# A change to a kernel

A Trainium2 kernel in Tile for eight cores. Each change is traced through the code before it is run; then its result is given, and at the end why.

## The inputs

From the reference program:

~~~python
D_MODEL = 2048
BATCH = 1
SEQ = 256
DEPTH = 1
CHUNK = 64
N_MEM = 256
MIX_WIDTH = D_MODEL
CONV_CH = MIX_WIDTH // 2
CONV_WIDTH = 31
SGU_CH = MIX_WIDTH - CONV_CH
SGU_GROUPS = 8
SGU_GROUP_DIM = SGU_CH // SGU_GROUPS
GMLP_CHUNK = 128
XA_HEADS = 4
XA_HEAD_DIM = D_MODEL // XA_HEADS
D_FF = 5632
MACARON_SCALE = 0.5
RMS_EPS = 1e-6
LN_EPS = 1e-5
kernel_name = "hybrid_conformer_conv_gmlp_macaron"
_drawn_inputs = setup_float32
def setup_float32(seed: int = 0) -> dict:
    key = jax.random.key(0)
    ks = jax.random.split(key, 32)
    L, D, F = DEPTH, D_MODEL, D_FF
    def nrm(k, shape, fan_in):
        return jax.random.normal(k, shape, jnp.float32) * (fan_in ** -0.5)
    def gain(k, shape):
        return 1.0 + 0.05 * jax.random.normal(k, shape, jnp.float32)
    def bias(k, shape, s=0.02):
        return s * jax.random.normal(k, shape, jnp.float32)
    return {
        "x": jax.random.normal(ks[0], (BATCH, SEQ, D), jnp.float32),
        "mem": jax.random.normal(ks[1], (BATCH, N_MEM, D), jnp.float32),
        "ffn1_norm": gain(ks[2], (L, D)),
        "ffn1_w_in": nrm(ks[3], (L, D, 2 * F), D),
        "ffn1_w_out": nrm(ks[4], (L, F, D), F),
        "mix_norm": gain(ks[5], (L, D)),
        "w_mix_in": nrm(ks[6], (L, D, 2 * CONV_CH + 2 * SGU_CH), D),
        "conv_w": nrm(ks[7], (L, CONV_WIDTH, CONV_CH), CONV_WIDTH),
        "conv_b": bias(ks[8], (L, CONV_CH)),
        "conv_ln_g": gain(ks[9], (L, CONV_CH)),
        "conv_ln_b": bias(ks[10], (L, CONV_CH)),
        "sgu_ln_g": gain(ks[11], (L, SGU_CH)),
        "sgu_ln_b": bias(ks[12], (L, SGU_CH)),
        "sgu_w": nrm(ks[13], (L, SGU_GROUPS, GMLP_CHUNK, GMLP_CHUNK), GMLP_CHUNK),
        "sgu_b": 1.0 + 0.1 * jax.random.normal(ks[14], (L, SGU_GROUPS, GMLP_CHUNK), jnp.float32),
        "out_norm_conv": gain(ks[15], (L, CONV_CH)),
        "out_norm_sgu": gain(ks[16], (L, SGU_CH)),
        "w_mix_out": nrm(ks[17], (L, MIX_WIDTH, D), MIX_WIDTH),
        "xattn_norm": gain(ks[18], (L, D)),
        "mem_norm": gain(ks[19], (L, D)),
        "w_q": nrm(ks[20], (L, D, D), D),
        "w_kv": nrm(ks[21], (L, D, 2 * D), D),
        "w_o": nrm(ks[22], (L, D, D), D),
        "ffn2_norm": gain(ks[23], (L, D)),
        "ffn2_w_in": nrm(ks[24], (L, D, 2 * F), D),
        "ffn2_w_out": nrm(ks[25], (L, F, D), F),
        "final_norm": gain(ks[26], (D,)),
    }
def setup_float32(seed=0):
    import zlib
    import numpy as np
    out = dict(_drawn_inputs(seed))
    spreads = {}
    factors = {'conv_b': 2.772,
     'conv_ln_b': 5.714,
     'sgu_ln_g': 3.541,
     'sgu_ln_b': 8.0,
     'xattn_norm': 8.0,
     'mem_norm': 8.0,
     'ffn2_norm': 3.941}
    for name, (base, spread) in spreads.items():
        noise = np.random.default_rng([zlib.crc32(name.encode()), seed]).standard_normal(out[name].shape)
        drawn = base * np.exp(spread * noise) if base else spread * noise
        out[name] = __import__('jax').numpy.asarray(drawn.astype(out[name].dtype))
    for name, factor in factors.items():
        out[name] = (out[name] * factor).astype(out[name].dtype)
    return out
def setup_inputs():
    return {k: jnp.asarray(v).astype(jnp.bfloat16) for k, v in setup_float32(0).items()}
~~~

## The kernel

This version passes the check below. Parts that the changes do not touch are left out, as marked.

~~~python
from contextlib import ExitStack, contextmanager
import concourse.bass as bass
import concourse.tile as tile
from concourse import mybir
from concourse.masks import make_identity
BF = mybir.dt.bfloat16
H = mybir.dt.float16
F32 = mybir.dt.float32
I32 = mybir.dt.int32
ALU = mybir.AluOpType
ACTF = mybir.ActivationFunctionType
AX = mybir.AxisListType
GROUPS = [list(range(8))]
ALL8 = ("core_a", "core_b", "hbm")
D = 2048
KT = 16
# ... lines 17 to 19 left out
def input_shard_spec():
    v = (None, ALL8)
    return {
# ... lines 23 to 35 left out
        "sgu_b": (None, ALL8, None),
        "out_norm_conv": v,
        "out_norm_sgu": v,
        "w_mix_out": (None, None, ALL8),
        "w_q": (None, None, ("core_a", "core_b")),
# ... lines 41 to 48 stand in the diff
        lat, pe, tmin = next(g)
        live.append([max(lat, tmin), prio, pe, g])
    t = 0.0
    while live:
        now = [x for x in live if x[0] <= t + 0.05]
# ... lines 54 to 60 stand in the diff
            x[0], x[2] = max(t + lat, tmin), pe
        except StopIteration:
            live.remove(x)
def kernel(tc, ins, outs):
    nc = tc.nc
    V, A, G, T, S = nc.vector, nc.scalar, nc.gpsimd, nc.tensor, nc.sync
    ET = mybir.EngineType
    pid_s = S.partition_id()
    pid_v = V.partition_id()
    with ExitStack() as es:
        es.enter_context(nc.allow_non_contiguous_dma(reason="small vectors"))
        const = es.enter_context(tc.tile_pool(name="const", bufs=1))
        wpool = es.enter_context(tc.tile_pool(name="wpool", bufs=1))
        act = es.enter_context(tc.tile_pool(name="act", bufs=1))
        work = es.enter_context(tc.tile_pool(name="work", bufs=2))
        psA = es.enter_context(tc.tile_pool(name="psA", bufs=5, space=bass.MemoryType.PSUM))
        psB = es.enter_context(tc.tile_pool(name="psB", bufs=3, space=bass.MemoryType.PSUM))
# ... lines 78 to 92 stand in the diff
        S.dma_start(out=vec1[:], in_=ins["ffn1_norm"][0, :].rearrange("(k p) -> k p", p=128))
        xn_t = act.tile([128, 2, D], BF, name="xn", tag="natA")
        xn = [xn_t[:, 0, :], xn_t[:, 1, :]]
        load(xn[0], ins["x"][0, 0:128, :])
        idf = const.tile([128, 128], F32, name="idf")
        make_identity(nc, idf[:])
        idb = const.tile([128, 128], BF, name="idb")
        V.tensor_copy(out=idb[:], in_=idf[:])
        idh = const.tile([128, 128], H, name="idh")
        V.tensor_copy(out=idh[:], in_=idf[:])
        onesf = const.tile([128, 128], F32, name="onesf")
        V.memset(onesf[:], 1.0)
        onesb = const.tile([128, 128], BF, name="onesb")
# ... lines 106 to 108 left out
        vecs = const.tile([64, 128], BF, name="vecs")
        V.memset(vecs[:], 0.0)
        apad = const.tile([128, 30 + 256], H, name="apad")
        V.memset(apad[:, 0:30], 0.0)
        sel = const.tile([128, 64], F32, name="sel")
        V.tensor_copy(out=sel[:], in_=idf[:, bass.ds((pid_v % 2) * 64, 64)])
# ... lines 115 to 118 left out
        def ffn_loads(pre, w_in, w_out):
            wv = w_in[0].rearrange("(k p) f -> p k f", p=128)
            win, wout, todo = [], [], []
            def one_in(gu, c0, cn, off, kc):
                if len(win) <= kc:
                    win.append(wpool.tile([128, 8, 1408], BF, name=f"{pre}win{kc}", tag=f"win{kc}"))
                load(
                    win[kc][:, :, off : off + cn],
                    wv[:, kc * 8 : kc * 8 + 8, bass.ds(pid_s * FPC + (gu * 5632 + c0), cn)],
                )
            def one_out(k):
                kp = 128 if k < 5 else 64
                t = wpool.tile([128, D], BF, name=f"{pre}wout{k}", tag=f"wout{k}")
                if k == 5:
                    G.memset(t[64:128, :], 0.0)
                load(t[:kp, :], w_out[0, F0[k] : F0[k] + kp, :])
                wout.append(t)
            for (gu, c0, cn), off in zip(SEG, OFF):
                for kc in range(2):
                    todo.append(lambda gu=gu, c0=c0, cn=cn, off=off, kc=kc: one_in(gu, c0, cn, off, kc))
            for k in range(6):
                todo.append(lambda k=k: one_out(k))
            return win, wout, todo
        win1, wout1, todo = ffn_loads("f1", ins["ffn1_w_in"], ins["ffn1_w_out"])
        todo[0]()
        todo[1]()
        load(xn[1], ins["x"][0, 128:256, :])
# ... lines 146 to 148 left out
        for h in range(2):
            t = const.tile([128, 256], BF, name=f"xso{h}")
            S.dma_start(out=t[:], in_=ins["x"][0, h * 128 : (h + 1) * 128, bass.ds(pid_s * 256, 256)])
            xs_own.append(t)
        wmi = wpool.tile([128, KT, 4, 128], BF, name="wmi")
        wmiv = ins["w_mix_in"][0].rearrange("(k p) f -> p k f", p=128)
# ... lines 155 to 190 stand in the diff
            return vT[:, row[nm] + i : row[nm] + i + 1]
        def rpow(out, ss, scale, eps, n=1):
# ... lines 193 to 210 stand in the diff
            A.activation(jk[:], src, ACTF.Square, accum_out=ss[:])
            rpow(r, ss[:], 1.0 / D, RMS_EPS)
        ex, sem = {}, {}
        cur = [None]
        @contextmanager
        def phase(stream, bufs):
            for nm, (shape, tag) in bufs.items():
                ex[nm] = act.tile(shape, H, name=nm, tag=tag)
            with tc.collective(
                replica_groups=GROUPS, shared_outs=[ex[n][:] for n in bufs], sems=len(bufs), stream=stream
            ) as c:
# ... lines 222 to 235 stand in the diff
        def off_g(f):
            return f * 128 if f < 2 else 640 + (f - 2) * 128
        def off_u(f):
            return 256 + f * 128 if f < 2 else 1024 + (f - 2) * 128
        def new_hid():
            hid = work.tile([128, 6, 128], H, name="hid")
            V.memset(hid[64:128, 5, :], 0.0)
            return hid
        def hid_evac(hid, f, gp, up, Rb):
            n = 128 if f < 5 else 64
            g = work.tile([128, 128], F32, name="ff_g", tag="w512", bufs=8)
            V.tensor_tensor(g[:n, :], gp, Rb[:n, :], ALU.mult)
            u = work.tile([128, 128], F32, name="ff_u", tag="w512", bufs=8)
            V.tensor_tensor(u[:n, :], up, Rb[:n, :], ALU.mult)
            th = work.tile([128, 128], F32, name="ff_th", tag="w512", bufs=8)
            A.activation(th[:n, :], g[:n, :], ACTF.Tanh, scale=0.5)
            V.tensor_tensor(u[:n, :], g[:n, :], u[:n, :], ALU.mult)
            V.scalar_tensor_tensor(hid[:n, f, :], th[:n, :], 1.0, u[:n, :], ALU.add, ALU.mult)
        def ffn_tile(win, xk, Rb, hid, f):
            ps = psA.tile([128, 2, 128], F32, name="ffps", tag="a")
            if f < 5:
                in_mm(win, xk, ps[:, 0, :], off_g(f))
                in_mm(win, xk, ps[:, 1, :], off_u(f))
                hid_evac(hid, f, ps[:, 0, :], ps[:, 1, :], Rb)
            else:
                in_mm(win, xk, ps[:, 0, :], 512)
                hid_evac(hid, f, ps[64:128, 0, :], ps[0:64, 0, :], Rb)
        def out_T(wout, hid, send, q):
            ps = psA.tile([128, 4, 128], F32, name="fops", tag="a")
            for c in range(4):
# ... lines 266 to 277 stand in the diff
            V.tensor_tensor(t1[:], r[:, 0:4, :], r[:, 4:8, :], ALU.add)
            t2 = work.tile([128, 2, 256], H, name="s8b", tag="w1k", bufs=5)
            V.tensor_tensor(t2[:], t1[:, 0:2, :], t1[:, 2:4, :], ALU.add)
            t3 = work.tile([128, 256], F32, name="s8c", tag="w1k", bufs=5)
            V.tensor_tensor(t3[:], t2[:, 0, :], t2[:, 1, :], ALU.add)
            return t3
        def x_pay(x, gname):
            pay = work.tile([128, 258], H, name="xpay", tag="pay", bufs=3)
            sq = work.tile([128, 2, 128], BF, name="xsq", tag="w512", bufs=8)
            A.activation(sq[:], x[:], ACTF.Square)
            for c in range(2):
                V.tensor_scalar(pay[:, c * 128 : c * 128 + 128], x[:, c, :], gcol(gname, c), None, ALU.mult)
            return pay, sq
        def x_send(pay, sq, nm):
# ... lines 292 to 299 stand in the diff
            V.tensor_reduce(out=st[:], in_=v, axis=AX.X, op=ALU.add)
            return st
        def bcast_rows(cols, n):
            dg = work.tile([128, 2, 128], F32, name="bdg", tag="w1k", bufs=5)
            for i in range(n):
                V.tensor_scalar(dg[:, i, :], idf[:], cols[:, i : i + 1], None, ALU.mult)
            ps = psB.tile([128, 2, 128], F32, name="bps", tag="s")
            T.matmul(ps[:, 0:n, :], onesf[:], dg[:, 0:n, :], start=True, stop=True)
            return ps
        def recv_x(nm):
            st = recv_stat(nm, 256, 1)
            r = work.tile([128, 1], F32, name="rx")
            rpow(r[:], st[:], 1.0 / D, RMS_EPS)
            e = ex[nm]
# ... lines 314 to 316 left out
        def rb_of(r):
            ps = bcast_rows(r, 1)
            Rb = work.tile([128, 128], F32, name="Rb")
            A.copy(Rb[:], ps[:, 0, :])
            return Rb
        x1, x2, x3, x3n, Rx, hid1, xres = {}, {}, {}, {}, {}, {}, {}
        xT = act.tile([128, KT, 256], H, name="xT", tag="xT")
        g1T = const.tile([128, 16], F32, name="g1T")
        gch = const.tile([128, 1], F32, name="gch")
        diag = const.tile([128, 31, 128], BF, name="diag")
# ... lines 327 to 333 stand in the diff
            r0 = 0
            for nm, src, n in [
                ("mem", ins["mem_norm"][0, :], 16),
                ("mix", ins["mix_norm"][0, :], 2),
                ("xattn", ins["xattn_norm"][0, :], 2),
                ("ffn2", ins["ffn2_norm"][0, :], 2),
                ("gconv", ins["out_norm_conv"][0, :], 1),
                ("gsgu", ins["out_norm_sgu"][0, :], 1),
            ]:
                G.dma_start(out=vecs[r0 : r0 + n, :], in_=src.rearrange("(k p) -> k p", p=128))
                row[nm] = r0
                r0 += n
            G.dma_start(out=vecs[r0 : r0 + 31, :], in_=ins["conv_w"][0, :, :])
            row["convw"] = r0
            def bload(nm, src, n):
                t = const.tile([128, n], BF, name=nm)
                G.dma_start(out=t[:], in_=src.partition_broadcast(128))
                w[nm] = t
            w["sw"] = const.tile([128, 128], BF, name="sw")
            G.dma_start(out=w["sw"][:], in_=ins["sgu_w"][0, 0, :, :])
            for nm, src in [("cb", ins["conv_b"][:, :]), ("sb", ins["sgu_b"][0, :, :])]:
                w[nm] = const.tile([128, 128], BF, name=nm)
                G.memset(w[nm][:], 0.0)
                G.dma_start(out=w[nm][0:1, :], in_=src)
            bload("clg", ins["conv_ln_g"][0, :], 128)
            bload("clb", ins["conv_ln_b"][0, :], 128)
            bload("slg", ins["sgu_ln_g"][0, :], 128)
            bload("slb", ins["sgu_ln_b"][0, :], 128)
            bload("gfin", ins["final_norm"][:], 256)
        def late_consts():
            pv = psB.tile([128, 64], BF, name="pv", tag="s")
# ... lines 365 to 371 left out
        def residuals():
            for h in range(2):
                pt = psB.tile([128, 2, 128], BF, name="xrp", tag="s")
# ... lines 375 to 382 left out
        def ffn1():
            yield (0, 0.3, 0)
            pv1 = psB.tile([128, 16], BF, name="pv1", tag="s")
            T.transpose(pv1[:], vec1[:], idb[0:16, 0:16])
            V.tensor_copy(out=g1T[:], in_=pv1[:])
            rr = work.tile([128, 2], F32, name="xrr")
            for h in range(2):
                hid1[h] = new_hid()
            ps = {}
            def gates(h, fs):
                for f in fs:
                    ps[h, f] = psA.tile([128, 2, 128], F32, name="ffps", tag="a")
                    in_mm(win1, xk1(h), ps[h, f][:, 0, :], off_g(f))
            def ups(h, fs):
                for f in fs:
                    in_mm(win1, xk1(h), ps[h, f][:, 1, :], off_u(f))
                    hid_evac(hid1[h], f, ps[h, f][:, 0, :], ps[h, f][:, 1, :], Rx[h])
            transpose_g(xn[0], g1T, xT, 0)
            row_ss(xn[0], rr[:, 0:1])
            gates(0, (0, 1))
            transpose_g(xn[1], g1T, xT, 1)
            row_ss(xn[1], rr[:, 1:2])
            small_loads()
            gates(1, (0, 1))
            for h in range(2):
                Rx[h] = rb_of(rr[:, h : h + 1])
            ups(0, (0, 1))
            ups(1, (0, 1))
            gates(0, (2, 3, 4))
            for h in range(2):
                ffn_tile(win1, xk1(h), Rx[h], hid1[h], 5)
            late_consts()
            ups(0, (2, 3, 4))
            diags(0, 31)
            for h, f in ((1, 2), (1, 3), (1, 4)):
# ... lines 418 to 428 stand in the diff
        def chain(h, ready):
            yield (0, 0, ready)
            t3 = sum8(f"rs1_{h}")
            x = act.tile([128, 2, 128], F32, name=f"x1_{h}", tag=f"x{h}", bufs=2)
            V.scalar_tensor_tensor(x[:].rearrange("p c t -> p (c t)"), t3[:], 0.25, xres[h][:].rearrange("p c t -> p (c t)"), ALU.mult, ALU.add)
            x1[h] = x
            pay, sq = x_pay(x, "mix")
            yield (2.2, 0.1, 0)
            x_send(pay, sq, f"e2_{h}")
            yield (HOP + 0.8, 2.1, 0)
            xk, r = recv_x(f"e2_{h}")
            pg = psA.tile([128, 2, 128], F32, name="mig", tag="a")
            for b in (1, 0):
                for k in range(KT):
                    T.matmul(pg[:, b, :], wmi[:, k, b, :], xk(k), start=(k == 0), stop=(k == KT - 1))
            Rb = rb_of(r)
            t = work.tile([128, 2, 128], F32, name="mi_t", tag="w1k", bufs=5)
            V.tensor_tensor(t[:], pg[:], Rb[:].unsqueeze(1).to_broadcast([128, 2, 128]), ALU.mult)
            th = work.tile([128, 128], F32, name="mi_th", tag="w512", bufs=8)
            A.activation(th[:], t[:, 1, :], ACTF.Tanh, scale=0.5)
            V.scalar_tensor_tensor(apad[:, 30 + h * 128 : 30 + h * 128 + 128], th[:], 1.0, t[:, 0, :], ALU.add, ALU.mult)
            yield (0, 2.1, 0)
            pu = psA.tile([128, 2, 128], F32, name="miu", tag="a")
            for k in range(KT):
                T.matmul(pu[:, 0, :], xk(k), wmi[:, k, 3, :], start=(k == 0), stop=(k == KT - 1))
            for k in range(KT):
                T.matmul(pu[:, 1, :], wmi[:, k, 2, :], xk(k), start=(k == 0), stop=(k == KT - 1))
            st = work.tile([128, 4], F32, name="mi_st")
            vs = work.tile([128, 128], F32, name="mi_vs")
            A.activation(vs[:], pu[:, 0, :], ACTF.Gelu, scale=r[:], accum_out=st[:, 2:3])
            jk = work.tile([128, 128], F32, name="mi_jk", tag="w512", bufs=8)
            A.activation(jk[:], vs[:], ACTF.Square, accum_out=st[:, 3:4])
            us = work.tile([128, 128], F32, name="mi_us")
            V.tensor_tensor(us[:], pu[:, 1, :], Rb[:], ALU.mult)
            A.activation(us[:], us[:], ACTF.Gelu)
            yield (0.1, 2.1, 0)
            pc = psB.tile([128, 128], F32, name="cps", tag="s")
            T.matmul(pc[:], onesb[:], w["cb"][:], start=True, stop=False)
            for k in range(31):
                T.matmul(pc[:], apad[:, h * 128 + k : h * 128 + k + 128], diag[:, k, :], start=False, stop=(k == 30))
# ... lines 469 to 476 stand in the diff
            V.tensor_scalar(mv[:].rearrange("p a b -> p (a b)"), s4[:], 1.0 / 1024, None, ALU.mult)
            mu = mv[:, :, 0]
            var = work.tile([128, 2], F32, name="mm_var")
            V.tensor_tensor(var[:], mu, mu, ALU.mult)
            V.tensor_tensor(var[:], mv[:, :, 1], var[:], ALU.subtract)
            rs = work.tile([128, 2], F32, name="mm_rs")
            rpow(rs[:], var[:], 1.0, LN_EPS, 2)
            pay = work.tile([128, 260], H, name="ypay", tag="pay", bufs=3)
            vn = work.tile([128, 128], F32, name="mm_vn", tag="w512", bufs=8)
            V.tensor_scalar(vn[:], vs[:], mv[:, 1, 0:1], rs[:, 1:2], ALU.subtract, ALU.mult)
            V.tensor_tensor(vn[:], vn[:], w["slg"][:], ALU.mult)
            vb = work.tile([128, 128], H, name="mm_vb", tag="w512", bufs=8)
            V.tensor_tensor(vb[:], vn[:], w["slb"][:], ALU.add)
            yield (1.9, 0.2, 0)
            pm = psB.tile([128, 128], F32, name="mmps", tag="s")
            T.matmul(pm[:], onesb[:], w["sb"][:], start=True, stop=False)
            T.matmul(pm[:], vb[:], swT[:], start=False, stop=True)
            yb = work.tile([128, 128], F32, name="mm_yb", tag="w512", bufs=8)
            V.tensor_tensor(yb[:], pm[:], us[:], ALU.mult)
            sq = work.tile([128, 128], BF, name="mm_sq", tag="w512", bufs=8)
            A.activation(sq[:], yb[:], ACTF.Square)
            V.tensor_scalar(pay[:, 128:256], yb[:], gcol("gsgu", 0), None, ALU.mult)
            sst = work.tile([128, 2], F32, name="mm_ss")
            z = work.tile([128, 128], F32, name="mm_z", tag="w512", bufs=8)
            V.tensor_scalar(z[:], cs[:], mv[:, 0, 0:1], rs[:, 0:1], ALU.subtract, ALU.mult)
            V.tensor_tensor(z[:], z[:], w["clg"][:], ALU.mult)
            V.tensor_tensor(z[:], z[:], w["clb"][:], ALU.add)
            th = work.tile([128, 128], F32, name="mm_th", tag="w512", bufs=8)
            A.activation(th[:], z[:], ACTF.Tanh, scale=0.5)
            y2 = work.tile([128, 128], H, name="mm_y2", tag="w512", bufs=8)
            V.scalar_tensor_tensor(y2[:], th[:], 1.0, z[:], ALU.add, ALU.mult)
            jk = work.tile([128, 128], F32, name="mi_jk", tag="w512", bufs=8)
            A.activation(jk[:], y2[:], ACTF.Square, scale=0.5, accum_out=sst[:, 0:1])
            yield (1.6, 0.2, 0)
            pss = psB.tile([128, 1], F32, name="ssps", tag="s")
            T.matmul(pss[:], sq[:], onesb[:, 0:1], start=True, stop=True)
            pt = psB.tile([128, 128], H, name="mmpt", tag="s")
# ... lines 514 to 521 stand in the diff
            r = work.tile([128, 2], F32, name="mo_r")
            rpow(r[:], st[:], 1.0 / 1024, RMS_EPS, 2)
            ps = psA.tile([128, 2, 2, 128], F32, name="mops", tag="a")
# ... lines 525 to 531 stand in the diff
            t = work.tile([128, 2, 2, 128], F32, name="mo_t", tag="w2k")
            for c in range(2):
                V.tensor_tensor(t[:, c, :, :], ps[:, c, :, :], Rb[:], ALU.mult)
            x = act.tile([128, 2, 128], F32, name=f"x2_{h}", tag=f"x{h}", bufs=2)
            V.tensor_tensor(x[:], t[:, :, 0, :], t[:, :, 1, :], ALU.add)
            V.tensor_tensor(x[:], x[:], x1[h][:], ALU.add)
            x2[h] = x
            pay, sq = x_pay(x, "xattn")
            yield (2.6, 0.1, 0)
            x_send(pay, sq, f"e5_{h}")
            yield (HOP + 0.5, 2.2, 0)
            nm = f"e5_{h}"
            e = ex[nm]
            xq = work.tile([128, KT, 64], H, name="xq", tag="w2k")
            src = e[:, :, 0:256].rearrange("p r (j t) -> p r j t", j=2)
            for j in range(2):
                V.tensor_copy(out=xq[:].rearrange("p (r j) t -> p r j t", j=2)[:, :, j, :], in_=src[:, :, j, bass.ds((pid_v % 2) * 64, 64)])
            st = recv_stat(nm, 256, 1)
            psq = psA.tile([128, 4, 64], F32, name="atq", tag="a")
# ... lines 551 to 557 stand in the diff
            V.tensor_copy(out=qT[:], in_=psq[:])
            r = work.tile([64, 1], F32, name="at_r")
            rpow(r[:], ps1[:], 512.0 / D, 512.0 * RMS_EPS)
            yield (0.5, 0.4, 0)
            if "kown" not in w:
                w["kown"] = True
                h2 = (pid_v // 2) * 2
                V.tensor_copy(out=kown[:].rearrange("p (a b) m -> p a (b m)", a=2), in_=ex["ek"][:, bass.ds(h2, 2), :])
            pss = psB.tile([64, 256], F32, name="atps", tag="s")
            for dt in range(4):
                T.matmul(pss[:], qT[:, dt, :], kown[:, dt, :], start=(dt == 0), stop=(dt == 3))
# ... lines 569 to 571 left out
            V.tensor_scalar(nb[:], mx[:], r[:], -1.0, ALU.mult, ALU.mult)
            ee = work.tile([64, 256], F32, name="at_e", tag="w1k", bufs=5)
            sm = work.tile([64, 1], F32, name="at_sm")
            A.activation(ee[:], pss[:], ACTF.Exp, bias=nb[:], scale=r[:], accum_out=sm[:])
            rc = work.tile([64, 1], F32, name="at_rc")
            V.reciprocal(out=rc[:], in_=sm[:])
            P = work.tile([64, 256], H, name="at_P", tag="w512", bufs=8)
            V.tensor_scalar(P[:], ee[:], rc[:], None, ALU.mult)
            yield (2.2, 0.2, 0)
            pt = psB.tile([128, 2, 64], H, name="atpt", tag="s")
# ... lines 582 to 589 stand in the diff
            e = ex[f"e6_{h}"][:].rearrange("p (hh tq) (mt t) -> p hh tq mt t", tq=2, mt=2)
            ps = psA.tile([128, 2, 128], F32, name="aops", tag="a")
            for c in range(2):
                i = 0
                for hh in range(4):
                    for mt in range(2):
                        T.matmul(ps[:, c, :], Bt[:, hh * 2 + mt, c * 128 : c * 128 + 128], e[:, hh, :, mt, :], start=(i == 0), stop=(i == 7))
                        i += 1
            x = act.tile([128, 2, 128], F32, name=f"x3_{h}", tag=f"x{h}", bufs=2)
            V.tensor_tensor(x[:], ps[:], x2[h][:], ALU.add)
            x3[h] = x
            pay, sq = x_pay(x, "ffn2")
            yield (1.0, 0.2, 0)
            x_send(pay, sq, f"e7_{h}")
            pt = psB.tile([128, 2, 128], F32, name="x3p", tag="s")
            for c in range(2):
                T.transpose(pt[:, c, :], x[:, c, :], idf[:])
            t = act.tile([128, 256], F32, name=f"x3n_{h}")
            A.copy(t[:], pt[:].rearrange("p c t -> p (c t)"))
            x3n[h] = t
            yield (HOP + 0.3, 0.1, 0)
            xk, r = recv_x(f"e7_{h}")
            hid = new_hid()
            for f in (0, 1, 5, 2, 3, 4):
                yield (0, 2.1 if f < 5 else 1.1, 0)
                if f == 0:
                    Rb2 = rb_of(r)
                ffn_tile(win2, xk, Rb2, hid, f)
            if h == 0:
                while not w.get("inB"):
# ... lines 620 to 630 stand in the diff
            V.scalar_tensor_tensor(x4[:], t3[:], 0.25, x3n[h][:], ALU.mult, ALU.add)
            pay = work.tile([128, 258], H, name="fpay", tag="pay", bufs=3)
            jk = work.tile([128, 256], BF, name="fjk", tag="w512", bufs=8)
# ... lines 634 to 641 stand in the diff
            rpow(r[:], st[:], 1.0 / D, RMS_EPS)
            o = work.tile([128, 8, 256], BF, name="fo", tag="big")
            V.tensor_scalar(o[:], ex[f"e9_{h}"][:, :, 0:256], r[:], None, ALU.mult)
            S.dma_start(out=outs[0][0, h * 128 : (h + 1) * 128, :], in_=o[:].rearrange("p r c -> p (r c)"))
        def kv_mm(wk_, ps, dt):
# ... lines 647 to 672 stand in the diff
                yield (1.0, 1.0, 0)
            vall = ex["ev"][:].rearrange("p r (d m) -> p r d m", d=2)
            for hh in range(4):
                ps = psA.tile([128, 2, 256], F32, name="Bps", tag="a")
                for mt in range(2):
                    i = 0
                    for R in (2 * hh, 2 * hh + 1):
                        for dt in range(2):
                            T.matmul(ps[:, mt, :], vall[:, R, dt, mt * 128 : mt * 128 + 128], w["wo"][:, R * 2 + dt, :], start=(i == 0), stop=(i == 3))
                            i += 1
                A.copy(Bt[:, hh * 2 : hh * 2 + 2, :], ps[:])
# ... lines 684 to 707 stand in the diff
                "rs1_1": ([128, 8, 256], "s1"),
                "e2_0": ([128, 8, 258], "s2"),
                "e2_1": ([128, 8, 258], "s3"),
                "e3_0": ([128, 8, 8], "t0"),
                "e4_0": ([128, 8, 260], "s4"),
                "e3_1": ([128, 8, 8], "t1"),
            }),
            ("kv", {"ek": ([128, 8, 512], "natA"), "ev": ([128, 8, 512], "xT")}),
            ("p2", {
                "e5_0": ([128, 8, 258], "s5"),
                "e4_1": ([128, 8, 260], "s0"),
                "e6_0": ([128, 8, 128], "u0"),
                "e5_1": ([128, 8, 258], "s1"),
                "e7_0": ([128, 8, 258], "s2"),
                "e6_1": ([128, 8, 128], "u1"),
                "e7_1": ([128, 8, 258], "s3"),
            }),
# ... lines 725 to 732 left out
        def ensure(nm):
            while nm not in ex:
                if open_ctx:
                    open_ctx.pop().__exit__(None, None, None)
                stream, bufs = SCHED.pop(0)
                c = phase(stream, bufs)
                c.__enter__()
# ... lines 740 to 749 stand in the diff
~~~

## The check

Each version is built for the chip and then run in the instruction-level simulator with its race detector on. The run must end, and the outputs must be finite and agree with the reference within bounds. A version can fail by a data race, a semaphore race, a deadlock, NaN or inf, wrong values, a read of memory that it has not written, or a refusal by the build. The simulator fills memory that was never written with NaN and refuses most reads of bytes that still belong to an earlier tile. Tile gives a tile its slot at its first write; tiles of one tag take their slots in the order in which the code first writes them, while other ready work may be reordered; a deadlock over slots is found when the kernel is built.

## Change 1, to the kernel above

~~~diff
--- before.py
+++ after.py
@@ -41,8 +41,25 @@
         "w_o": (None, None, ALL8),
     }
 HOP, HOP3, HOP6 = 3.6, 2.0, 2.6
-DEPTH2 = 2
-T0 = 10.0
+BEHIND = {
+    "rs1_0": 3,
+    "rs1_1": 0,
+    "e2_0": 3,
+    "e2_1": 2,
+    "e3_0": 2,
+    "e3_1": 0,
+    "e4_0": 4,
+    "ek": 0,
+    "ev": 0,
+    "e5_0": 2,
+    "e4_1": 1,
+    "e6_0": 1,
+    "e5_1": 1,
+    "e7_0": 1,
+    "e6_1": 1,
+    "e7_1": 20,
+}
+T0, TK, TV = 10.0, 17.0, 21.0
 def run_steps(threads):
     live = []
     for prio, g in threads:
@@ -54,7 +71,7 @@
         if not now:
             t = min(x[0] for x in live)
             continue
-        x = min(now, key=lambda z: (z[1], z[0]))
+        x = min(now, key=lambda z: (0 if z[2] < 0.25 else z[1], z[0]))
         t += x[2]
         try:
             lat, pe, tmin = next(x[3])
@@ -78,15 +95,17 @@
         loads = []
         depth = [3]
         queue = []
+        gate = [None]
+        def after(i, on, why):
+            tc.add_manual_dep(
+                i.ins, on.ins.name, mybir.DependencyInfo(mybir.DependencyClass.Sync, mybir.DependencyReason.DATA), reason=why
+            )
         def load(out, in_):
             i = S.dma_start(out=out, in_=in_)
-            if len(loads) >= depth[0]:
-                tc.add_manual_dep(
-                    i.ins,
-                    loads[-depth[0]].ins.name,
-                    mybir.DependencyInfo(mybir.DependencyClass.Sync, mybir.DependencyReason.DATA),
-                    reason="pace loads",
-                )
+            if gate[0] is not None:
+                after(i, gate[0], "behind a send")
+            elif len(loads) >= depth[0]:
+                after(i, loads[-depth[0]], "pace loads")
             loads.append(i)
             return i
         vec1 = const.tile([16, 128], BF, name="vec1")
@@ -155,36 +174,34 @@
         for b in (1, 0, 2, 3):
             load(wmi[:, :, b, :], wmiv[:, :, bass.ds(pid_s * 128 + b * 1024, 128)])
         wkvv = ins["w_kv"][0].rearrange("(k p) f -> p k f", p=128)
-        def load_mem():
-            t = act.tile([128, 2, D], BF, name="memn", tag="natA")
-            for h in range(2):
-                load(t[:, h, :], ins["mem"][0, h * 128 : (h + 1) * 128, :])
-            return [t[:, 0, :], t[:, 1, :]]
-        def load_16(v, tag, nm):
-            t = wpool.tile([128, KT, 256], BF, name=nm, tag=tag)
+        def get(nm, shape, tag, dt=BF):
+            if nm not in w:
+                w[nm] = wpool.tile(shape, dt, name=nm, tag=tag)
+            return w[nm]
+        def q_mem(h):
+            if "memn" not in w:
+                w["memn"] = act.tile([128, 2, D], BF, name="memn", tag="natA")
+            load(w["memn"][:, h, :], ins["mem"][0, h * 128 : (h + 1) * 128, :])
+        def q_16(nm, tag, v, c):
+            load(get(nm, [128, KT, 256], tag)[:, c * 8 : c * 8 + 8, :], v[:, c * 8 : c * 8 + 8, :])
+        def q_mo(b):
+            v = ins["w_mix_out"][0].rearrange("(k p) f -> p k f", p=128)
+            load(get(f"wmo{b}", [128, 8, 256], f"wout{4+b}")[:], v[:, b * 8 : b * 8 + 8, :])
+        def q_q(c):
+            wqv = ins["w_q"][0].rearrange("(k p) f -> p k f", p=128)
+            load(get(f"wq{c}", [128, 4, 512], f"wout{c}")[:], wqv[:, c * 4 : c * 4 + 4, :])
+        wov = ins["w_o"][0].rearrange("(k p) f -> p k f", p=128)
+        w = {}
+        def two(fn, *a):
             for c in range(2):
-                load(t[:, c * 8 : c * 8 + 8, :], v[:, c * 8 : c * 8 + 8, :])
-            return t
-        def load_kv(b):
-            return load_16(wkvv[:, :, bass.ds(pid_s * 256 + b * 2048, 256)], f"wk{b}", f"wkv{b}")
-        def load_wo():
-            return load_16(ins["w_o"][0].rearrange("(k p) f -> p k f", p=128), "wk0", "wo")
-        def load_mo():
-            v = ins["w_mix_out"][0].rearrange("(k p) f -> p k f", p=128)
-            r = []
-            for b in range(2):
-                t = wpool.tile([128, 8, 256], BF, name=f"wmo{b}", tag=f"wout{4+b}")
-                load(t[:], v[:, b * 8 : b * 8 + 8, :])
-                r.append(t)
-            return r
-        def load_q():
-            wqv = ins["w_q"][0].rearrange("(k p) f -> p k f", p=128)
-            r = []
-            for c in range(4):
-                t = wpool.tile([128, 4, 512], BF, name=f"wq{c}", tag=f"wout{c}")
-                load(t[:], wqv[:, c * 4 : c * 4 + 4, :])
-                r.append(t)
-            return r
+                queue.append(lambda c=c: fn(*a, c))
+        two(q_mem)
+        two(q_16, "wk", "wk0", wkvv[:, :, bass.ds(pid_s * 256, 256)])
+        two(q_16, "wv", "wk1", wkvv[:, :, bass.ds(pid_s * 256 + 2048, 256)])
+        two(q_mo)
+        for c in range(4):
+            queue.append(lambda c=c: q_q(c))
+        two(q_16, "wo", "wk0", wov)
         vT = const.tile([128, 64], F32, name="vT")
         row = {}
         def gcol(nm, i):
@@ -193,18 +210,20 @@
             p = ss.shape[0]
             V.tensor_scalar(out, ss, scale, eps, ALU.mult, ALU.add)
             G.tensor_tensor(out, out, mhalf[0:p, 0:n], ALU.pow)
+        def transpose_q(src, gT, dst, h, q):
+            pt = psB.tile([128, 4, 128], BF, name="npt", tag="s")
+            for j in range(4):
+                T.transpose(pt[:, j, :], src[:, (q * 4 + j) * 128 : (q * 4 + j + 1) * 128], idb[:])
+            if q % 2 == 0:
+                gb = gT[:, q * 4 : q * 4 + 4].unsqueeze(2).to_broadcast([128, 4, 128])
+                V.tensor_tensor(dst[:, q * 4 : q * 4 + 4, h * 128 : (h + 1) * 128], pt[:], gb, ALU.mult)
+            else:
+                for j in range(4):
+                    k = q * 4 + j
+                    A.activation(dst[:, k, h * 128 : (h + 1) * 128], pt[:, j, :], ACTF.Copy, scale=gT[:, k : k + 1])
         def transpose_g(src, gT, dst, h):
             for q in range(4):
-                pt = psB.tile([128, 4, 128], BF, name="npt", tag="s")
-                for j in range(4):
-                    T.transpose(pt[:, j, :], src[:, (q * 4 + j) * 128 : (q * 4 + j + 1) * 128], idb[:])
-                if q % 2 == 0:
-                    gb = gT[:, q * 4 : q * 4 + 4].unsqueeze(2).to_broadcast([128, 4, 128])
-                    V.tensor_tensor(dst[:, q * 4 : q * 4 + 4, h * 128 : (h + 1) * 128], pt[:], gb, ALU.mult)
-                else:
-                    for j in range(4):
-                        k = q * 4 + j
-                        A.activation(dst[:, k, h * 128 : (h + 1) * 128], pt[:, j, :], ACTF.Copy, scale=gT[:, k : k + 1])
+                transpose_q(src, gT, dst, h, q)
         def row_ss(src, r):
             jk = work.tile([128, D], BF, name="nxs", tag="big")
             ss = work.tile([128, 1], F32, name="nss")
@@ -222,14 +241,19 @@
                 sem.update(zip(bufs, c.sems))
                 cur[0] = c
                 yield
-        def gather(nm, src):
+        def send(nm, src, last, pattern):
             ensure(nm)
-            inc = cur[0].remote_dma_broadcast_einops(ex[nm][:].bitcast(I32), src.bitcast(I32), remote_sem=sem[nm], repeat="R p f -> S p R f")
+            inc = cur[0].remote_dma_broadcast_einops(ex[nm][:].bitcast(I32), src.bitcast(I32), remote_sem=sem[nm], **pattern)
             cur[0].wait_inc(sem[nm], inc, acquire=[ex[nm][:]])
-        def a2a(nm, src):
-            ensure(nm)
-            inc = cur[0].remote_dma_broadcast_einops(ex[nm][:].bitcast(I32), src.bitcast(I32), remote_sem=sem[nm], rearrange="R p S f -> S p R f")
-            cur[0].wait_inc(sem[nm], inc, acquire=[ex[nm][:]])
+            gate[0] = last
+            for _ in range(BEHIND.get(nm, 0)):
+                if queue:
+                    queue.pop(0)()
+            gate[0] = None
+        def gather(nm, src, last):
+            send(nm, src, last, {"repeat": "R p f -> S p R f"})
+        def a2a(nm, src, last):
+            send(nm, src, last, {"rearrange": "R p S f -> S p R f"})
         def in_mm(win, xk, ps, off):
             for k in range(KT):
                 T.matmul(ps, win[k // 8][:, k % 8, off : off + 128], xk(k), start=(k == 0), stop=(k == KT - 1))
@@ -266,12 +290,12 @@
                 ct = q * 4 + c
                 for k in range(6):
                     T.matmul(ps[:, c, :], wout[k][:, ct * 128 : ct * 128 + 128], hid[:, k, :], start=(k == 0), stop=(k == 5))
-            A.copy(send[:, q * 4 : q * 4 + 4, :], ps[:])
+            return A.copy(send[:, q * 4 : q * 4 + 4, :], ps[:])
         def out_N(wout, hid, send, q):
             ps = psA.tile([128, 512], F32, name="fops2", tag="a")
             for k in range(6):
                 T.matmul(ps[:], hid[:, k, :], wout[k][:, q * 512 : q * 512 + 512], start=(k == 0), stop=(k == 5))
-            A.copy(send[:, q * 512 : q * 512 + 512], ps[:])
+            return A.copy(send[:, q * 512 : q * 512 + 512], ps[:])
         def sum8(nm):
             r = ex[nm]
             t1 = work.tile([128, 4, 256], H, name="s8a", tag="w2k")
@@ -292,8 +316,8 @@
             ps = psB.tile([128, 1], F32, name="ssps", tag="s")
             for c in range(2):
                 T.matmul(ps[:], sq[:, c, :], onesb[:, 0:1], start=(c == 0), stop=(c == 1))
-            V.tensor_copy(out=pay[:, 256:258].bitcast(F32), in_=ps[:])
-            gather(nm, pay[:])
+            last = V.tensor_copy(out=pay[:, 256:258].bitcast(F32), in_=ps[:])
+            gather(nm, pay[:], last)
         def recv_stat(nm, c0, n):
             st = work.tile([128, n], F32, name=f"rst{n}")
             v = ex[nm][:, :, c0 : c0 + 2 * n].bitcast(F32).rearrange("p r s -> p s r")
@@ -327,7 +351,6 @@
         swT = const.tile([128, 128], BF, name="swT")
         kown = const.tile([128, 4, 256], H, name="kown")
         Bt = const.tile([128, 8, 256], H, name="Bt")
-        w = {}
         def xk1(h):
             return lambda k: xT[:, k, h * 128 : (h + 1) * 128]
         def small_loads():
@@ -418,11 +441,11 @@
                 ffn_tile(win1, xk1(h), Rx[h], hid1[h], f)
             residuals()
             for h in range(2):
-                send = work.tile([128, 16, 128], H, name="rs_send", tag="big")
+                snd = work.tile([128, 16, 128], H, name="rs_send", tag="big")
                 for q in range(4):
                     yield (0, 1.6, 0)
-                    out_T(wout1, hid1[h], send, q)
-                a2a(f"rs1_{h}", send[:].rearrange("p (s c) t -> p s (c t)", s=8))
+                    last = out_T(wout1, hid1[h], snd, q)
+                a2a(f"rs1_{h}", snd[:].rearrange("p (s c) t -> p s (c t)", s=8), last)
             w["ffn1"] = True
             yield (0, 0, 0)
         mixst = {}
@@ -469,8 +492,8 @@
             cs = work.tile([128, 128], F32, name="mi_cs")
             A.activation(cs[:], pc[:], ACTF.Identity, accum_out=st[:, 0:1])
             jk2 = work.tile([128, 128], F32, name="mi_jk", tag="w512", bufs=8)
-            A.activation(jk2[:], cs[:], ACTF.Square, accum_out=st[:, 1:2])
-            gather(f"e3_{h}", st[:].bitcast(H))
+            last = A.activation(jk2[:], cs[:], ACTF.Square, accum_out=st[:, 1:2])
+            gather(f"e3_{h}", st[:].bitcast(H), last)
             yield (HOP3 + 0.8, 0, 0)
             s4 = recv_stat(f"e3_{h}", 0, 4)
             mv = work.tile([128, 2, 2], F32, name="mm_mv")
@@ -514,8 +537,8 @@
             T.transpose(pt[:], y2[:], idh[:])
             V.tensor_scalar(pay[:, 0:128], pt[:], gch[:], None, ALU.mult)
             V.tensor_copy(out=sst[:, 1:2], in_=pss[:])
-            V.tensor_copy(out=pay[:, 256:260].bitcast(F32), in_=sst[:])
-            gather(f"e4_{h}", pay[:])
+            last = V.tensor_copy(out=pay[:, 256:260].bitcast(F32), in_=sst[:])
+            gather(f"e4_{h}", pay[:], last)
             yield (HOP + 0.3, 2.1, 0)
             e = ex[f"e4_{h}"]
             st = recv_stat(f"e4_{h}", 256, 2)
@@ -525,7 +548,7 @@
             for c in range(2):
                 for b in range(2):
                     for R in range(8):
-                        T.matmul(ps[:, c, b, :], w["wmo"][b][:, R, c * 128 : c * 128 + 128], e[:, R, b * 128 : b * 128 + 128], start=(R == 0), stop=(R == 7))
+                        T.matmul(ps[:, c, b, :], w[f"wmo{b}"][:, R, c * 128 : c * 128 + 128], e[:, R, b * 128 : b * 128 + 128], start=(R == 0), stop=(R == 7))
             pb = bcast_rows(r, 2)
             Rb = work.tile([128, 2, 128], F32, name="mo_Rb", tag="w1k", bufs=5)
             A.copy(Rb[:], pb[:])
@@ -551,7 +574,7 @@
             for dt in range(4):
                 for k in range(KT):
                     w["q%d" % h] = True
-                    T.matmul(psq[:, dt, :], w["wq"][k // 4][:, k % 4, dt * 128 : dt * 128 + 128], xq[:, k, :], start=(k == 0), stop=(k == KT - 1))
+                    T.matmul(psq[:, dt, :], w[f"wq{k // 4}"][:, k % 4, dt * 128 : dt * 128 + 128], xq[:, k, :], start=(k == 0), stop=(k == KT - 1))
             ps1 = psB.tile([64, 1], F32, name="atp1", tag="s")
             T.matmul(ps1[:], sel[:], st[:], start=True, stop=True)
             qT = work.tile([128, 4, 64], H, name="qT", tag="w512", bufs=8)
@@ -582,8 +605,8 @@
             for mt in range(2):
                 T.transpose(pt[:, mt, :], P[:, mt * 128 : mt * 128 + 128], idh[0:64, 0:64])
             pay = work.tile([128, 128], H, name="ppay", tag="pay", bufs=3)
-            V.tensor_copy(out=pay[:], in_=pt[:].rearrange("p a b -> p (a b)"))
-            gather(f"e6_{h}", pay[:])
+            last = V.tensor_copy(out=pay[:], in_=pt[:].rearrange("p a b -> p (a b)"))
+            gather(f"e6_{h}", pay[:], last)
             yield (HOP6 + 0.3, 1.1, 0)
             while not w.get("B"):
                 yield (1.0, 0, 0)
@@ -620,11 +643,11 @@
                     yield (0.5, 0, 0)
             else:
                 w["inB"] = True
-            send = work.tile([128, D], H, name="rs_send", tag="big")
+            snd = work.tile([128, D], H, name="rs_send", tag="big")
             for q in range(4):
                 yield (0.2, 1.6, 0)
-                out_N(wout2, hid, send, q)
-            a2a(f"rs2_{h}", send[:].rearrange("p (s c) -> p s c", s=8))
+                last = out_N(wout2, hid, snd, q)
+            a2a(f"rs2_{h}", snd[:].rearrange("p (s c) -> p s c", s=8), last)
             yield (HOP + 0.5, 0, 0)
             t3 = sum8(f"rs2_{h}")
             x4 = work.tile([128, 256], F32, name="x4", tag="w1k", bufs=5)
@@ -634,8 +657,8 @@
             ss = work.tile([128, 1], F32, name="fss")
             A.activation(jk[:], x4[:], ACTF.Square, accum_out=ss[:])
             V.tensor_tensor(pay[:, 0:256], x4[:], w["gfin"][:], ALU.mult)
-            V.tensor_copy(out=pay[:, 256:258].bitcast(F32), in_=ss[:])
-            gather(f"e9_{h}", pay[:])
+            last = V.tensor_copy(out=pay[:, 256:258].bitcast(F32), in_=ss[:])
+            gather(f"e9_{h}", pay[:], last)
             yield (HOP + 2.0, 0, 0)
             st = recv_stat(f"e9_{h}", 256, 1)
             r = work.tile([128, 1], F32, name="fr")
@@ -647,26 +670,28 @@
             for k in range(KT):
                 T.matmul(ps[:, dt, :], wk_[:, k, dt * 128 : dt * 128 + 128], w["memT"][:, k, :], start=(k == 0), stop=(k == KT - 1))
         def memory():
-            yield (0, 2.2, 15)
+            yield (0, 0.3, 12)
             w["memT"] = act.tile([128, KT, 256], H, name="memT", tag="xT")
             rm = work.tile([128, 2], F32, name="mrr")
             for h in range(2):
-                transpose_g(w["memn"][h], vT[:, row["mem"] : row["mem"] + 16], w["memT"], h)
-                row_ss(w["memn"][h], rm[:, h : h + 1])
-            pb = bcast_rows(rm, 2)
-            Rm = work.tile([128, 256], F32, name="Rm", tag="Rm", bufs=1)
-            A.copy(Rm[:], pb[:].rearrange("p a t -> p (a t)"))
+                for q in range(4):
+                    transpose_q(w["memn"][:, h, :], vT[:, row["mem"] : row["mem"] + 16], w["memT"], h, q)
+                    yield (0.5, 0.3, 0)
             for b, nm in ((0, "ek"), (1, "ev")):
                 ps = psA.tile([128, 2, 256], F32, name="kvps", tag="a")
                 for dt in range(2):
-                    yield (0, 2.1, 0)
+                    yield (0, 2.1, TK if b == 0 else TV)
+                    if b == 0:
+                        row_ss(w["memn"][:, dt, :], rm[:, dt : dt + 1])
                     kv_mm(w["wk"] if b == 0 else w["wv"], ps, dt)
+                if b == 0:
+                    yield (0, 0.5, 0)
+                    pb = bcast_rows(rm, 2)
+                    Rm = work.tile([128, 256], F32, name="Rm", tag="Rm", bufs=1)
+                    A.copy(Rm[:], pb[:].rearrange("p a t -> p (a t)"))
                 t = work.tile([128, 2, 256], H, name="kvt")
-                V.tensor_tensor(t[:], ps[:], Rm[:].unsqueeze(1).to_broadcast([128, 2, 256]), ALU.mult)
+                w[nm + "l"] = V.tensor_tensor(t[:], ps[:], Rm[:].unsqueeze(1).to_broadcast([128, 2, 256]), ALU.mult)
                 w[nm] = t
-                if b == 0:
-                    w["wo"] = load_wo()
-            w["kv_done"] = True
         def make_B():
             yield (0, 1.0, 41)
             while not w.get("ev_sent"):
@@ -684,24 +709,6 @@
                 if hh < 3:
                     yield (0, 1.0, 0)
             w["B"] = True
-        def loader():
-            yield (0, 0, 1)
-            depth[0] = DEPTH2
-            w["memn"] = load_mem()
-            w["wk"] = load_kv(0)
-            w["wv"] = load_kv(1)
-            while not w.get("ffn1"):
-                yield (0.5, 0, 0)
-            w["wmo"] = load_mo()
-            w["wq"] = load_q()
-            while "wo" not in w:
-                yield (0.5, 0, 0)
-            for f in todo2[0:8]:
-                f()
-            while not w.get("q1"):
-                yield (0.5, 0, 0)
-            for f in todo2[8:]:
-                f()
         SCHED = [
             ("p1", {
                 "rs1_0": ([128, 8, 256], "s0"),
@@ -740,10 +747,11 @@
                 open_ctx.append(c)
                 if stream == "kv":
                     for n in ("ek", "ev"):
-                        gather(n, w[n][:].rearrange("p d m -> p (d m)"))
+                        gather(n, w[n][:].rearrange("p d m -> p (d m)"), w[n + "l"])
                     w["ev_sent"] = True
         win2, wout2, todo2 = ffn_loads("f2", ins["ffn2_w_in"], ins["ffn2_w_out"])
+        queue += todo2
         ensure("rs1_0")
         with tc.manual_schedule():
-            run_steps([(3, ffn1()), (0, chain(0, T0)), (1, chain(1, T0 + 6.6)), (4, memory()), (4, make_B()), (2, loader())])
+            run_steps([(3, ffn1()), (0, chain(0, T0)), (2, chain(1, T0 + 6.6)), (1, memory()), (4, make_B())] )
             open_ctx.pop().__exit__(None, None, None)
~~~

### Trace

1. Hunks in order.
 - `BEHIND`, `T0, TK, TV`: load counts per send, and start times. `DEPTH2` goes.
 - `run_steps`: the key becomes 0 for a step with `z[2] < 0.25`, else its priority.
 - `load`: a `gate` edge replaces pacing when set.
 - Loaders become `queue` closures on tags natA, wk0, wk1, wout0 to wout5; names move into `w`.
 - `transpose_q` is split out of `transpose_g`.
 - `send` pops `queue` after each send; `gather` and `a2a` take `last`.
 - `out_T`, `out_N`, `x_send` and each other send site return or pass `last`.
 - `wmo` and `wq` reads are renamed.
 - `memory()` is re-cut into smaller steps; tags xT, natA, PSUM "a" and "s".
 - `loader()` is removed; `queue += todo2`; priorities are chain 0 = 0, memory = 1, chain 1 = 2, ffn1 = 3, make_B = 4.

2. Queue contents. `two(q_mem)` 2, wk 2, wv 2, mo 2, q 4, wo 2: 14 items. Then `todo2`: win pieces followed by 6 wout. `SEG` is left out, but the layout bounds it. `off_g` and `off_u` give g at 0–255, u at 256–511 and, for f=5 at 512, u in rows 0:64 and g in rows 64:128. Then come g at 640–1023 and u at 1024–1407. Contiguous runs are g@0, u@256 (320 columns), g@576 (448) and u@1024 (384), so at least 4 segments and 8 win pieces. The removed `todo2[0:8]` agrees with 8.

3. Pops. rs1_0 3, e2_0 3, e2_1 2, e3_0 2, e4_0 4: exactly the first 14. For `todo2`: e5_0 2, e4_1 1, e6_0 1, e5_1 1, e7_0 1, e6_1 1 make 7. The eighth win piece and all wout wait for e7_1 (20). Does chain 0's FFN2 read that piece before e7_1 is sent? The schedule decides.

4. `run_steps` by hand, early part. ffn1 runs at 0.3, then out_T steps at 1.9, 3.5, 5.1, 6.7 (rs1_0 sent; memn and wk c0 queued out), 8.3, 9.9, 11.5. At 11.5 chain 0 (ready 10, pe 0) takes `sum8`, next ready 13.7. ffn1 finishes at 13.1, sending rs1_1. memory (tmin 12) starts at 13.4, so `w["memn"]` exists. xT's readers are all emitted before memT is written.

5. Middle. e2_0 at 13.8 pops wk c1 and both wv pieces. Memory quarters run at 13.4, 14.2, 15.0, 15.8, 16.6, 17.4, 18.2; chain 1 starts at 16.6. Chain 0 gates run at 20.3, e2_1 goes at 20.4 (wmo0, wmo1; wout1's readers ended at 13.1). Chain 0 up runs at 22.5, the last memory quarter at 22.8, and e3_0 at 24.9 (wq0, wq1).

6. Does wo take tag wk0 before wk has been read? Memory's K matmuls are emitted at 27.3 and 29.4, the V ones at 32.0 and 34.3. Chain 0's e4_0 comes at 34.5 and only then pops wo. The order is correct, by a narrow margin in the model, and the generator order is deterministic. `row_ss` writes both columns of rm before `bcast_rows`, so Rm is written before use.

7. Phases. After e4_0, chain 1 gates 36.6, up 38.7; chain 0 output step 40.8; chain 1 conv and e3_1 at 42.9. e5_0 is sent at 44.0 and `ensure` then closes p1 and runs kv. e3_1 precedes that, and `w["ek"]`, `w["ev"]` and their `"l"` entries exist since 29.9 and 34.3. The nested sends reset `gate[0] = None` before e5_0 sets its own, so no edge leaks.

8. Later part. make_B runs hh 0 at 45.9, then 46.9 and 47.9, with wo issued. Chain 0 q step 50.3; e4_1 at 50.5; make_B ends 51.5; scores 51.9; e6_0 at 54.3. Chain 1 output step 56.5; chain 0's x3 at 58.3; e5_1 at 59.2; e7_0 at 59.5. Six win pieces, numbers 0 to 5, are out.

9. Chain 1 is ready again at 63.3 with pe 2.2 and runs its q step to 65.5, then yields `yield (0.5, 0.4, 0)`, ready 66.0. Its pe 0.4 is not below 0.25, so its key is 2. Chain 0 (ready 63.4, pe 0.1, key 0) runs `recv_x` at 65.6 and enters the f loop. Each iteration yields `yield (0, 2.1 if f < 5 else 1.1, 0)`, so it is always ready at once with key 0.
 - f=0 at 67.7 and f=1 at 69.8 need g@0 and u@256: pieces 0–3, present.
 - f=5 at 70.9 needs columns 512–639: pieces 2–5, present.
 - f=2 at 73.0 calls `in_mm(win, xk, ps[:, 1, :], off_u(f))` with off_u(2)=1024: pieces 6 and 7, popped by e6_1 and e7_1.

10. Can chain 1 get in between? At 67.7, 69.8, 70.9 and 73.0 the candidates are chain 0 with key 0 and chain 1 with key 2; `min` takes chain 0 each time. Chain 1 next runs only when chain 0 reaches `while not w.get("inB")`, after f=4. So e6_1 and e7_1 are both emitted after every h=0 FFN2 tile. Another order of `SEG` would change only which f is hit, since the six tiles read every segment; more segments would leave more unwritten.

11. What the read meets. `f2win0` and `f2win1` exist and own their slots from their first pieces, so Python raises no error. Columns 1024–1407 of both have no write by these tiles when the f=2 matmul is emitted. Those bytes last held f1win weights. Dependencies follow emission order: the later load becomes a write after the read and cannot feed it. The check refuses most reads of bytes that still belong to an earlier tile. The removed `loader` had issued `todo2[0:8]` whole, waiting only for wo; that guarantee went with it.

12. Remaining places. `w[f"wmo{b}"]` and `w[f"wq{k // 4}"]` match the names that `get` stores. wout2's first reader is chain 1's out_N, emitted after e7_1; chain 0's waits on `inB`. `gate` edges point from a load to an earlier instruction, so they add no cycle by themselves. The Trainium skill says a DMA's wait sits on its issuing sequencer, so a gated load stalls only SP's later loads. PSUM shapes and tags are unchanged.

13. Weighing: one fault is certain under the deterministic step order, namely FFN2 for h=0 reading win2 columns whose loads are queued behind e6_1 and e7_1. Nothing before it fails in the walk. The forecast is a refused read of bytes not written by this tile; if the bytes were let through, stale FFN1 weights would give wrong values instead.

Verdict before the run: it reads memory that it has not written, or goes out of bounds (chance of passing: 7 in 100).

### Result

The version read memory that it had not written, or went out of bounds.

~~~text
concourse.bass_interp.WorkerFailure: Worker process crashed during simulation: 1 (exit code 1), 2 (exit code 1), 3 (exit code 1), 4 (exit code 1), 5 (exit code 1), 6 (exit code 1), 7 (exit code 1), 8 (exit code 1)
Worker 1 raised RuntimeError: Attempt to read data for sbuf tensor f2win0_1627 (id: 189) accessed memory that's potentially conflicting with
- f1win0_142 (line 143, id: 17)
(The other workers' errors are in this exception's `raised`,
~~~

## Trying a fix

Steps 9 to 11 found this fault: the read of `f2win0_1627` meeting `f1win0_142` fits the f=2 up matmul on unwritten columns 1024–1407. The first eight win pieces must be popped by chain 0's own `e7_0`, before its tiles; two more there supply that.

~~~diff
--- before.py
+++ after.py
@@ -56,5 +56,5 @@
     "e6_0": 1,
     "e5_1": 1,
-    "e7_0": 1,
+    "e7_0": 3,
     "e6_1": 1,
     "e7_1": 20,
~~~

Pops after `e5_0` become 2, 1, 1, 1 and 3, so all eight win pieces precede chain 0's FFN2 tiles. `e6_1` then pops wout piece 0 into the slot of `wq0`, but chain 1 sends it after its own query matmuls, so the last reader is already emitted. The remaining five follow at `e7_1`. The risks are a left-out `SEG` with more pieces, the narrow order of `e5_1` before `e7_0`, and a later fault that this read hid. Chance of passing: 83 in 100.

The patched version passed the check.

The run confirms that the read is cured (the patched version was not run on a chip). Two loads move forward behind `e7_0`, and `e6_1` now brings a wout piece; nothing of the change is lost. "Pops after `e5_0`" includes that send's own 2. "Must be popped by chain 0's own `e7_0`" is too strong: a pop before the tile loop would also serve. The count of eight rests on the left-out `SEG`; the order of `e5_1` before `e7_0` stays unguarded.

## Why change 1 failed

The rule comes from the check: most reads of a tile, a matmul's of its weights among them, may touch only bytes that have been written to that tile. Before the change, `for f in todo2[0:8]` in `loader` emitted all the win pieces together, and no send of chain 1 stood between two of them. A chip would be harmed too: the later load follows the read, so the matmul would use FFN1 weights (not run).

The trace in hindsight. The forecast was right, and the patched version's pass supports steps 9 to 11, which decided it. Step 6 is false in "by a narrow margin": wo takes `wk0`, whose last readers are the K matmuls at 29.4, against e4_0 at 34.5, a margin of 5.1. Step 12 is false in "stalls only SP's later loads": the output store `S.dma_start(out=outs[0]...` is also issued on SP. Step 12 is false too in "wout2's first reader is chain 1's out_N": when chain 1 sets `inB`, chain 0's waiting step has pe 0 and runs at once, both chains are then ready 0.2 later, and key 0 lets chain 0's `out_N` go first; both still follow e7_1. Step 11's "waiting only for wo" leaves out the loader's earlier wait for `ffn1`. Steps 2 and 9 rest on the left-out `SEG`, inferred from the offsets and `todo2[0:8]`; no result prints it. Step 12's remark that gate edges add no cycle agrees with the pass: the patched version was built and run to its end with them.

To carry over. When weight loads move from a loader into a queue popped by sends, count the pops emitted before each reader, and check that every send of another thread that the count relies on is emitted before the reader.
